# A change to a kernel

A Trainium2 kernel in Tile. Each change is traced through the code before it is run; then its result is given, and at the end why.

## The inputs

From the reference program:

~~~python
D_MODEL = 1024
BATCH = 1
SEQ = 256
DEPTH = 2
HEAD_DIM = 64
ATTN_HEADS_PER_GROUP = 8
DILATED_GROUPS = ((128, 1), (512, 4), (2048, 16))
N_GROUPS = 3
ATTN_QKV_WIDTH = N_GROUPS * ATTN_HEADS_PER_GROUP * HEAD_DIM
ATTN_OUT_WIDTH = ATTN_HEADS_PER_GROUP * HEAD_DIM
ROPE_THETA = 10000.0
BAND_BLOCK = 128
LRU_WIDTH = D_MODEL
LRU_BLOCKS = 16
LRU_BLOCK_DIM = LRU_WIDTH // LRU_BLOCKS
LRU_CONV_WIDTH = 4
LRU_C = 8.0
CONV_WIDTH = D_MODEL
CONV_KERNEL = 31
MLP_HIDDEN = 4 * D_MODEL
N_BRANCHES = 3
N_IN = 3 * ATTN_QKV_WIDTH + 2 * LRU_WIDTH + 2 * CONV_WIDTH + N_BRANCHES * D_MODEL
IN_SPLITS = (ATTN_QKV_WIDTH, 2 * ATTN_QKV_WIDTH, 3 * ATTN_QKV_WIDTH,
             3 * ATTN_QKV_WIDTH + LRU_WIDTH, 3 * ATTN_QKV_WIDTH + 2 * LRU_WIDTH,
             3 * ATTN_QKV_WIDTH + 2 * LRU_WIDTH + 2 * CONV_WIDTH)
EPS = 1e-6
NEG_INF = -1e30
kernel_name = 'hybrid_dilated_attn_rglru_conformer_gated_trunk'
~~~

The reference program's inputs, by name, type and shape:

~~~text
x: float32 [1, 256, 1024]
positions: int32 [1, 256]
norm_mix_pre: float32 [2, 1024]
norm_mix_post: float32 [2, 1024]
norm_mlp_pre: float32 [2, 1024]
norm_mlp_post: float32 [2, 1024]
w_in: float32 [2, 1024, 11776]
w_o_attn: float32 [2, 512, 1024]
lru_conv_w: float32 [2, 4, 1024]
lru_conv_b: float32 [2, 1024]
lru_wa: float32 [2, 16, 64, 64]
lru_ba: float32 [2, 1024]
lru_wx: float32 [2, 16, 64, 64]
lru_bx: float32 [2, 1024]
lru_lambda: float32 [2, 1024]
w_o_lru: float32 [2, 1024, 1024]
conv_dw_w: float32 [2, 31, 1024]
conv_dw_b: float32 [2, 1024]
conv_ln_g: float32 [2, 1024]
conv_ln_b: float32 [2, 1024]
w_o_conv: float32 [2, 1024, 1024]
w_out: float32 [2, 1024, 1024]
w_mlp_up: float32 [2, 1024, 4096]
w_mlp_down: float32 [2, 4096, 1024]
~~~

## The kernel

This version passes the check below.

~~~python
from contextlib import ExitStack
import concourse.bass as bass
import concourse.tile as tile
from concourse import mybir
from concourse._compat import with_exitstack
F32 = mybir.dt.float32
F32R = mybir.dt.float32r
I32 = mybir.dt.int32
AF = mybir.ActivationFunctionType
OP = mybir.AluOpType
P = 128
T = 256
D = 1024
L = 2
H = 8
NTAP = 31
EPS = 1e-6
CHUNK = 2048
HALF = CHUNK // 2
TAP0, BA, BX, LNG, LNB = 0, 248, 256, 264, 272
NHALF = 280
CW, CB, LAM, DWB = 280, 312, 320, 328
NPAR = 336
C_M0, C_M1, C_INV = 0, 384, 1152
NCONST = 1153
TWO_PI_BIG = (25856.0, -120.0, -0.0732421875, 0.0002593994140625, 9.98377799987793e-07,
              -2.7066562324762344e-09)
TWO_PI = (6.283203125, -1.7814338207244873e-05, -3.4824552130885422e-09)
ROUND = 12582912.0
PI = 3.14159250
def chunk_plan():
    q0, k0, v0, lx0, lg0, gl0, br0 = 0, 1536, 3072, 4608, 5632, 6656, 8704
    plan = []
    def ws(name, mat, c0, c1=None):
        plan.append((name, "ws", mat, (c0, c0 + P if c1 is None else c1)))
    def qk(j):
        for g in range(3):
            for nm, base in (("q", q0), ("k", k0)):
                plan.append((f"{nm}{g}{j}", "rope", "w_in", base + g * 512 + j * 256))
    def v():
        for g in range(3):
            for kb in range(2):
                plan.append((f"v{g}{kb}", "as", "w_in", (kb, v0 + g * 512)))
    for i in range(8):
        ws(f"glu{i}", "w_in", gl0 + i * P, gl0 + D + i * P)
        if i % 2 == 1:
            ws(f"lx{i // 2}", "w_in", lx0 + (i // 2) * 256)
    for j in range(4):
        ws(f"lg{j}", "w_in", lg0 + j * 256)
    qk(0)
    for j in range(4):
        ws(f"gb{j}", "w_in", br0 + D + j * 256)
        ws(f"ob{j}", "w_o_lru", j * 256)
    v()
    qk(1)
    for n in ("ga", "gc"):
        for j in range(4):
            ws(f"{n}{j}", "w_in", br0 + (0 if n == "ga" else 2 * D) + j * 256)
    for c in range(2):
        plan.append((f"oa{c}", "oa", "w_o_attn", c * 512))
    for j in range(4):
        ws(f"oc{j}", "w_o_conv", j * 256)
    for c in range(2):
        for kb in range(2):
            plan.append((f"wo{c}{kb}", "as", "w_out", (kb, c * 512)))
    for kb in range(9):
        if kb < 8:
            ws(f"up{2 * kb}", "w_mlp_up", (2 * kb) * 256)
            ws(f"up{2 * kb + 1}", "w_mlp_up", (2 * kb + 1) * 256)
        if kb > 0:
            for c in range(2):
                plan.append((f"dn{kb - 1}{c}", "as", "w_mlp_down", (kb - 1, c * 512)))
    return plan
PLAN = chunk_plan()
NCH = len(PLAN)
CIDX = {p[0]: i for i, p in enumerate(PLAN)}
NSLOT = 28
NRAW = 3
NHI = 4
LATENCY = {"PE": 200, "ACT": 220, "DVE": 260, "POOL": 200, "DMA": 150}
SAME = {"PE": 0, "ACT": 110, "DVE": 60, "POOL": 60, "DMA": 0}
DMA_RATE = 0.36
DMA_DELAY = 2000
class Buf:
    def __init__(self, sch, pool, shape, dt, tag, name):
        self.sch, self.pool, self.shape, self.dt, self.tag, self.name = sch, pool, shape, dt, tag, name
        self.t = None
        self.log = []
        self.left = 0
        self.held = False
    def __getitem__(self, idx):
        if not isinstance(idx, tuple):
            idx = (idx,)
        reg, n = [], 1
        for i, d in enumerate(self.shape):
            e = idx[i] if i < len(idx) else slice(None)
            if isinstance(e, int):
                reg.append((e, e + 1))
            else:
                lo, hi, _ = e.indices(d)
                reg.append((lo, hi))
            if i:
                n *= reg[-1][1] - reg[-1][0]
        return View(self, tuple(reg), n, lambda t: t[idx])
    def all(self):
        return self[tuple(slice(None) for _ in self.shape)]
class View:
    def __init__(self, buf, reg, n, fn):
        self.buf, self.reg, self.n, self.fn = buf, reg, n, fn
    def map(self, f, n=None):
        g = self.fn
        return View(self.buf, self.reg, self.n if n is None else n, lambda t: f(g(t)))
    def f32(self):
        return self.map(lambda a: a.bitcast(F32))
    def ap(self):
        b = self.buf
        if b.t is None:
            b.t = b.pool.tile(list(b.shape), b.dt, tag=b.tag, name=b.name, bufs=b.sch.cap[b.tag])
        return self.fn(b.t)
    @property
    def psum(self):
        return self.buf.tag in ("mm", "tp", "sc")
class Op:
    __slots__ = ("eng", "cost", "fn", "bufs", "preds", "succs", "soft", "npred", "prio", "ready", "table", "idx",
                 "order")
def overlap(a, b):
    return all(x[0] < y[1] and y[0] < x[1] for x, y in zip(a, b))
class Sched:
    def __init__(self):
        self.ops, self.cap = [], {}
    def buf(self, pool, shape, dt, tag, name, cap):
        self.cap[tag] = cap
        return Buf(self, pool, tuple(shape), dt, tag, name)
    def op(self, eng, cost, fn, reads, writes, table=None):
        o = Op()
        o.eng, o.cost, o.fn, o.table, o.idx = eng, cost, fn, table, len(self.ops)
        o.succs, o.soft, o.bufs, o.order = [], [], [], []
        preds = set()
        for v, w in [(v, False) for v in reads] + [(v, True) for v in writes]:
            b = v.buf
            for reg, pw, p in b.log:
                if p is not o and (w or pw) and overlap(reg, v.reg):
                    preds.add(p)
            if b not in o.bufs:
                o.bufs.append(b)
                b.left += 1
        for v, w in [(v, False) for v in reads] + [(v, True) for v in writes]:
            v.buf.log.append((v.reg, w, o))
        o.preds = preds
        for p in preds:
            p.succs.append(o)
        self.ops.append(o)
        return o
    def follow(self, a, b):
        a.order.append(b)
        b.preds = b.preds | {a}
    def before(self, a, b):
        a.soft.append(b)
    def run(self):
        import heapq
        def lat(p, e):
            if p.eng == "DMA":
                return DMA_DELAY
            return SAME[e] if p.eng == e else LATENCY[p.eng]
        indeg = {}
        for o in self.ops:
            indeg[o] = 0
        nxt = {o: [(s, lat(o, s.eng)) for s in o.succs] + [(s, 0) for s in o.order] + [(s, 0) for s in o.soft]
               for o in self.ops}
        for o in self.ops:
            for s, _ in nxt[o]:
                indeg[s] += 1
        topo = [o for o in self.ops if indeg[o] == 0]
        for o in topo:
            for s, _ in nxt[o]:
                indeg[s] -= 1
                if indeg[s] == 0:
                    topo.append(s)
        assert len(topo) == len(self.ops), "cycle"
        for o in reversed(topo):
            o.prio = o.cost + max((q + s.prio for s, q in nxt[o]), default=0)
        engines = ("PE", "ACT", "DVE", "POOL", "DMA")
        ready = {e: [] for e in engines}
        free = {e: 0 for e in engines}
        room = dict(self.cap)
        table = None
        events = []
        for o in self.ops:
            o.npred = len(o.preds)
            o.ready = 0
            if o.npred == 0:
                heapq.heappush(events, (0, o.idx, "r", o))
        emitted, now, left = [], 0, len(self.ops)
        while left:
            while events and events[0][0] <= now:
                _, _, kind, o = heapq.heappop(events)
                if kind == "r":
                    heapq.heappush(ready[o.eng], (-o.prio, o.idx, o))
                elif kind == "f":
                    for b in o.bufs:
                        b.left -= 1
                        if b.left == 0:
                            room[b.tag] += 1
            for e in engines:
                if free[e] > now or not ready[e]:
                    continue
                skipped, pick = [], None
                while ready[e]:
                    item = heapq.heappop(ready[e])
                    o = item[2]
                    need = {}
                    for b in o.bufs:
                        if not b.held:
                            need[b.tag] = need.get(b.tag, 0) + 1
                    if all(room[t] >= k for t, k in need.items()):
                        pick = o
                        break
                    skipped.append(item)
                for item in skipped:
                    heapq.heappush(ready[e], item)
                if pick is None:
                    continue
                o = pick
                for b in o.bufs:
                    if not b.held:
                        b.held = True
                        room[b.tag] -= 1
                cost = o.cost
                if o.table is not None and o.table != table:
                    table = o.table
                    cost += 1280
                free[e] = now + cost
                emitted.append(o)
                left -= 1
                heapq.heappush(events, (now + cost, o.idx, "f", o))
                heapq.heappush(events, (now + cost, o.idx, "w", o))
                for s in o.order:
                    s.npred -= 1
                    s.ready = max(s.ready, now + cost)
                    if s.npred == 0:
                        heapq.heappush(events, (s.ready, s.idx, "r", s))
                for s in o.succs:
                    s.npred -= 1
                    s.ready = max(s.ready, now + cost + lat(o, s.eng))
                    if s.npred == 0:
                        heapq.heappush(events, (s.ready, s.idx, "r", s))
            if not left:
                break
            later = [f for f in free.values() if f > now]
            if events:
                later.append(max(events[0][0], now))
            later = [t for t in later if t > now or (events and events[0][0] <= now)]
            if not later:
                print(sorted(b.name for b in {b for o in self.ops for b in o.bufs} if b.held and b.left and b.tag == "s2"))
            assert later, ("no progress", room, [(e, ready[e][0][2].bufs[-1].name) for e in engines if ready[e]])
            now = min(later)
        self.span = now
        for o in emitted:
            o.fn()
@with_exitstack
def trunk_kernel(ctx: ExitStack, tc: tile.TileContext, x_d, pos_d, w_d, lruw_d, par_d, gain_d, const_d, id_d, out_d):
    nc = tc.nc
    cp = ctx.enter_context(tc.tile_pool(name="cp", bufs=1))
    wp = ctx.enter_context(tc.tile_pool(name="wp", bufs=1))
    sp = ctx.enter_context(tc.tile_pool(name="sp", bufs=1))
    pp = ctx.enter_context(tc.tile_pool(name="pp", bufs=1, space=bass.MemoryType.PSUM))
    S = Sched()
    def keep(name, shape, dt=F32):
        return S.buf(cp, shape, dt, name, name, 1)
    def slot(name, dt=F32, shape=(P, 2, T)):
        return S.buf(sp, shape, dt, "s2", name, NSLOT)
    def mm_ps(name, shape=(P, 2, T)):
        return S.buf(pp, shape, F32, "mm", name, 4)
    def tp_ps(name, shape=(P, 4, P)):
        return S.buf(pp, shape, F32, "tp", name, 2)
    def stat(name):
        return S.buf(sp, (P, 1), F32, "st", name, 32)
    def aps(*xs):
        return sum(isinstance(x, View) for x in xs)
    def val(x):
        return x.ap() if isinstance(x, View) else x
    def views(*xs):
        return [x for x in xs if isinstance(x, View)]
    TABLE = {AF.Exp: "e", AF.Tanh: "e", AF.Sqrt: "q", AF.Sin: "s"}
    def act(out, in_, func, scale=1.0, bias=0.0, accum=None):
        cost = 0.833 * in_.n + (51 if in_.psum else 93) + 93 * aps(scale, bias) + (95 if accum else 0)
        def fn():
            if func is AF.Copy and not isinstance(scale, View) and scale == 1.0:
                nc.scalar.copy(out.ap(), in_.ap())
                return
            kw = {}
            if isinstance(bias, View) or bias != 0.0:
                kw["bias"] = val(bias)
            if accum is not None:
                kw["accum_out"] = accum.ap()
            nc.scalar.activation(out.ap(), in_.ap(), func, scale=val(scale), **kw)
        return S.op("ACT", cost, fn, [in_] + views(scale, bias), [out] + views(accum), TABLE.get(func))
    def tt(out, a, b, op):
        return S.op("DVE", 1.042 * out.n + 68,
                    lambda: nc.vector.tensor_tensor(out=out.ap(), in0=a.ap(), in1=b.ap(), op=op), [a, b], [out])
    def stt(out, a, s, b, op0, op1):
        return S.op("DVE", 1.042 * out.n + 68 + 61 * aps(s),
                    lambda: nc.vector.scalar_tensor_tensor(out=out.ap(), in0=a.ap(), scalar=val(s), in1=b.ap(),
                                                           op0=op0, op1=op1), [a, b] + views(s), [out])
    def ts(out, a, s1, op0, s2=None, op1=None):
        rate = 1.042 if a.psum or out.psum else 0.521
        def fn():
            kw = {} if op1 is None else {"op1": op1}
            nc.vector.tensor_scalar(out=out.ap(), in0=a.ap(), scalar1=val(s1), scalar2=val(s2), op0=op0, **kw)
        return S.op("DVE", rate * out.n + 68 + 61 * aps(s1, s2), fn, [a] + views(s1, s2), [out])
    def recip(out, a):
        return S.op("DVE", 8.3 * out.n + 68, lambda: nc.vector.reciprocal(out=out.ap(), in_=a.ap()), [a], [out])
    def dma(eng, out, in_, nbytes, after=()):
        def fn():
            o = out.ap() if isinstance(out, View) else out
            i = in_.ap() if isinstance(in_, View) else in_
            eng.dma_start(out=o, in_=i)
        return S.op("DMA", max(nbytes / DMA_RATE / 1e3, 350), fn, views(in_), views(out))
    def memset(out, v):
        return S.op("POOL", 60 + 0.5 * out.n, lambda: nc.gpsimd.memset(out.ap(), v), [], [out])
    def matmuls(items):
        cost = 0
        reads, writes, seen = [], [], set()
        for out, lhs, rhs, start, stop in items:
            n = rhs.n
            cost += n * 0.4266 if lhs.buf.dt == F32R else n * 1.69
            for v, l in ((lhs, reads), (rhs, reads), (out, writes)):
                k = (id(v.buf), v.reg, l is writes)
                if k not in seen:
                    seen.add(k)
                    l.append(v)
        def fn():
            for out, lhs, rhs, start, stop in items:
                nc.tensor.matmul(out.ap(), lhsT=lhs.ap(), rhs=rhs.ap(), start=start, stop=stop)
        return S.op("PE", cost, fn, reads, writes)
    def transposes(items):
        def fn():
            for out, a in items:
                nc.tensor.transpose(out.ap(), a.ap(), ident.all().ap())
        return S.op("PE", 109 * len(items), fn, [a for _, a in items] + [ident.all()], [o for o, _ in items])
    last_main = [None]
    def main(items, *more):
        for it in (items,) + more:
            o = matmuls(it)
            if last_main[0] is not None:
                S.follow(last_main[0], o)
            last_main[0] = o
        return o
    def split(hi, lo, src, scale=None):
        if scale is None:
            act(hi, src, AF.Copy)
            tt(lo, src, hi.f32(), OP.subtract)
        else:
            act(hi, src, AF.Copy, scale=scale)
            stt(lo, src, scale, hi.f32(), OP.mult, OP.subtract)
    prepped = {}
    used = [0, 0]
    def weights(l, name):
        c = CIDX[name]
        assert c == used[l], (name, c, used[l])
        used[l] += 1
        nm = f"{name}_{l}"
        raw = S.buf(wp, (P, CHUNK), F32, "raw", f"raw_{nm}", NRAW)
        dma(nc.sync, raw.all(), w_d[l * NCH + c], CHUNK * P * 4)
        out = []
        for s in range(2):
            hi = S.buf(wp, (P, HALF), F32R, "whi", f"whi_{nm}{s}", NHI)
            lo = S.buf(wp, (P, HALF), F32R, "wlo", f"wlo_{nm}{s}", NHI)
            split(hi.all(), lo.all(), raw[:, s * HALF:(s + 1) * HALF])
            out.append((hi, lo))
        return out
    x_sb = keep("x_sb", (P, 2, D))
    ident = keep("ident", (P, P))
    const = keep("const", (P, NCONST))
    par = keep("par", (P, L, NPAR))
    parh = keep("parh", (P, L, NHALF))
    posi = keep("posi", (P, T), I32)
    ones = keep("ones", (P, P))
    nhalf = keep("nhalf", (P, 1))
    epsc = keep("epsc", (P, 1))
    halfpi = keep("halfpi", (P, 1))
    n4sp = keep("n4sp", (P, L, 8))
    p2sp = keep("p2sp", (P, L, 8))
    cosT = keep("cosT", (P, T))
    sinT = keep("sinT", (P, T))
    nsinT = keep("nsinT", (P, T))
    mask = [const[:, C_M0:C_M0 + 384], const[:, C_M1:C_M1 + 768]]
    invf = const[:, C_INV:C_INV + 1]
    def gain_bc(i, name, eng=None):
        g = S.buf(sp, (P, D), F32, "gb", name, 2)
        dma(eng or nc.gpsimd, g.all(), bass.AP(tensor=gain_d.tensor, offset=gain_d.offset + i * D,
                                               ap=[[0, P], [1, D]]), D * P * 4)
        return g
    def rstd_of(ss, name):
        v = stat(f"v_{name}")
        ts(v.all(), ss.all(), 1.0 / D, OP.mult, EPS, OP.add)
        r = stat(f"r_{name}")
        S.op("POOL", 480, lambda: nc.gpsimd.tensor_tensor(out=r.all().ap(), in0=v.all().ap(),
                                                          in1=nhalf.all().ap(), op=OP.pow),
             [v.all(), nhalf.all()], [r.all()])
        return r
    def alloc_h(name):
        hi = [S.buf(sp, (P, 4, T), F32R, "hh", f"hh_{name}_{b}", 2) for b in range(2)]
        lo = [S.buf(sp, (P, 4, T), F32R, "hl", f"hl_{name}_{b}", 2) for b in range(2)]
        return hi, lo
    def sumsq(src, name, scale=1.0):
        s = stat(f"ss_{name}")
        j = slot(f"jk_{name}", shape=(P, 512))
        act(j.all(), src, AF.Square, scale=scale, accum=s.all())
        return s
    def halves_rstd(s2, name):
        sm = stat(f"sm_{name}")
        tt(sm.all(), s2[0].all(), s2[1].all(), OP.add)
        return rstd_of(sm, name)
    def xhalf(t, c):
        return x_sb[:, t, c * 512:(c + 1) * 512]
    def half(g, c):
        return g[:, c * 512:(c + 1) * 512]
    def to_h(t, c, src, h, name):
        ps = tp_ps(f"pt_{name}{t}{c}")
        transposes([(ps[:, k, :], src[:, k * P:(k + 1) * P]) for k in range(4)])
        split(h[0][c][:, :, t * P:(t + 1) * P], h[1][c][:, :, t * P:(t + 1) * P], ps.all())
    def pre_norm(t, gain, h, name):
        r = halves_rstd([sumsq(xhalf(t, c), f"{name}{t}{c}") for c in range(2)], f"{name}{t}")
        for c in range(2):
            xn = slot(f"xn_{name}{t}{c}", shape=(P, 512))
            stt(xn.all(), xhalf(t, c), r.all(), half(gain, c), OP.mult, OP.mult)
            to_h(t, c, xn, h, name)
    def hk(h, k, sl=slice(None)):
        return h[0][k // 4][:, k % 4, sl], h[1][k // 4][:, k % 4, sl]
    def pk(hs, ls, k, sl=slice(None)):
        return hs[k // 2][:, k % 2, sl], ls[k // 2][:, k % 2, sl]
    def gained(acc, gain, c, name, scale=None):
        m = slot(name, shape=(P, 512))
        if scale is None:
            tt(m.all(), acc, half(gain, c), OP.mult)
        else:
            stt(m.all(), acc, scale, half(gain, c), OP.mult, OP.mult)
        return m
    def add_residual(t, c, m, r):
        stt(xhalf(t, c), m.all(), r.all(), xhalf(t, c), OP.mult, OP.add)
    memset(nhalf.all(), -0.5)
    dma(nc.sync, x_sb[:, 0, :], x_d[0:P, :], D * P * 4)
    g_pre0 = gain_bc(0, "g_pre0", nc.sync)
    dma(nc.sync, x_sb[:, 1, :], x_d[P:2 * P, :], D * P * 4)
    dma(nc.gpsimd, posi.all(), bass.AP(tensor=pos_d.tensor, offset=pos_d.offset, ap=[[0, P], [1, T]]), P * T * 4)
    dma(nc.gpsimd, ident.all(), id_d, P * P * 4)
    dma(nc.gpsimd, const.all(), const_d, NCONST * P * 4)
    dma(nc.gpsimd, par.all(), par_d, L * NPAR * P * 4)
    memset(ones.all(), 1.0 / D)
    memset(epsc.all(), EPS)
    memset(halfpi.all(), 1.57079632679)
    h0 = alloc_h("mix0")
    for t in range(2):
        pre_norm(t, g_pre0, h0, "mix0")
    ts(parh.all(), par[:, :, :NHALF], 0.5, OP.mult)
    def softplus():
        lam = par[:, :, LAM:LAM + 8]
        ab, e, d, s, s2, acc = (keep(f"sp_{n}", (P, L, 8)).all() for n in ("ab", "e", "d", "s", "s2", "acc"))
        act(ab, lam, AF.Abs)
        act(e, ab, AF.Exp, scale=-1.0)
        ts(d, e, 2.0, OP.add)
        recip(d, d)
        tt(s, e, d, OP.mult)
        tt(s2, s, s, OP.mult)
        ts(acc, s2, 1.0 / 17, OP.mult, 1.0 / 15, OP.add)
        for k in range(13, 0, -2):
            tt(acc, acc, s2, OP.mult)
            ts(acc, acc, 1.0 / k, OP.add)
        stt(acc, acc, 2.0, s, OP.mult, OP.mult)
        ts(d, lam, -1.0, OP.mult, 0.0, OP.max)
        tt(acc, acc, d, OP.add)
        ts(n4sp.all(), acc, -4.0, OP.mult)
        ts(p2sp.all(), acc, 2.0, OP.mult)
    def rope_tables():
        r, nh, t4, nl, ra = (slot(f"rt_{n}", shape=(P, T)).all() for n in ("r", "nh", "t4", "nl", "ra"))
        S.op("DVE", 340, lambda: nc.vector.tensor_copy(r.ap(), posi.all().ap()), [posi.all()], [r])
        ts(r, r, invf, OP.mult)
        def nround(dst, src, k):
            ts(dst, src, k, OP.mult, ROUND, OP.add)
            ts(dst, dst, ROUND, OP.subtract)
        def sub(dst, n, c):
            stt(dst, n, -c, r, OP.mult, OP.add)
        inv2pi = 0.15915494309189535
        nround(nh, r, inv2pi / 4096.0)
        for c in TWO_PI_BIG[:3]:
            sub(r, nh, c)
        sub(t4, nh, TWO_PI_BIG[3])
        nround(nl, t4, inv2pi)
        sub(r, nl, TWO_PI[0])
        sub(r, nh, TWO_PI_BIG[3])
        sub(r, nl, TWO_PI[1])
        sub(r, nh, TWO_PI_BIG[4])
        sub(r, nl, TWO_PI[2])
        sub(r, nh, TWO_PI_BIG[5])
        nround(nl, r, inv2pi)
        sub(r, nl, TWO_PI[0])
        sub(r, nl, TWO_PI[1])
        ts(r, r, PI, OP.min, -PI, OP.max)
        act(sinT.all(), r, AF.Sin)
        stt(ra, r, -1.0, r, OP.mult, OP.max)
        act(cosT.all(), ra, AF.Sin, scale=-1.0, bias=halfpi.all())
        ts(nsinT.all(), sinT.all(), -1.0, OP.mult)
    rope_tables()
    softplus()
    def ws_items(ps, j, w, rhs, nk=8, pitch=P, off=0):
        hi, lo = w
        a, b = [], []
        for k in range(nk):
            s = slice(k * pitch + off, k * pitch + off + P)
            mh, ml = rhs(k)
            a.append((ps[:, j, :], hi[:, s], mh, k == 0, False))
            a.append((ps[:, j, :], hi[:, s], ml, False, False))
            b.append((ps[:, j, :], lo[:, s], mh, False, k == nk - 1))
        return a, b
    def ws_mm(ps, w, rhs):
        first = last_main[0]
        for j in range(2):
            main(*ws_items(ps, j, w[j], rhs))
    def as_items(accs, w, act_of, k0, kb, kend):
        for t in range(2):
            pass
    for l in range(L):
        if l == 0:
            h = h0
        hr = lambda k, h=h: hk(h, k)
        g_post = gain_bc(4 * l + 1, f"g_post{l}")
        merged = {}
        upad, cacc, taps = {}, {}, {}
        starts = {}
        def gemm(name, w, ps, rhs):
            n0 = len(S.ops)
            ws_mm(ps, w, rhs)
            starts[name] = S.ops[n0]
        def p1(buf, i):
            return buf[:, l, i:i + 1]
        def conv_pair(j):
            u2 = upad[j]
            c2 = slot(f"c{j}_{l}")
            cacc[j] = c2
            ops = []
            for s in range(2):
                i = 2 * j + s
                act(c2[:, s, :], u2[:, s, 30:30 + T], AF.Identity, scale=p1(parh, TAP0 + 240 + i),
                    bias=p1(par, DWB + i))
            for k in range(30):
                for s in range(2):
                    i = 2 * j + s
                    ops.append(stt(c2[:, s, :], u2[:, s, k:k + T], p1(parh, TAP0 + k * 8 + i), c2[:, s, :],
                                   OP.mult, OP.add))
            taps[j] = ops
        def glu(i):
            w = weights(l, f"glu{i}")
            ps = mm_ps(f"glu{i}_{l}")
            gemm(f"glu{i}", w, ps, hr)
            if i % 2 == 0:
                upad[i // 2] = S.buf(sp, (P, 2, 288), F32, "upad", f"upad{i}_{l}", 4)
                memset(upad[i // 2][:, :, 0:30], 0.0)
            u2 = upad[i // 2]
            th = slot(f"gth{i}_{l}", shape=(P, T))
            act(th.all(), ps[:, 1, :], AF.Tanh, scale=0.5)
            stt(u2[:, i % 2, 30:30 + T], th.all(), 1.0, ps[:, 0, :], OP.add, OP.mult)
            if i % 2 == 1:
                conv_pair(i // 2)
        lu, luh, lul, lru = {}, {}, {}, {}
        def lx(j):
            w = weights(l, f"lx{j}")
            ps = mm_ps(f"lx{j}_{l}")
            gemm(f"lx{j}", w, ps, hr)
            xp = S.buf(sp, (P, 2, 260), F32, "xp", f"xp{j}_{l}", 2)
            memset(xp[:, :, 0:3], 0.0)
            act(xp[:, :, 3:3 + T], ps.all(), AF.Copy)
            u = slot(f"lu{j}_{l}")
            for s in range(2):
                i = 2 * j + s
                act(u[:, s, :], ps[:, s, :], AF.Identity, scale=p1(par, CW + 24 + i), bias=p1(par, CB + i))
            for k in range(3):
                for s in range(2):
                    i = 2 * j + s
                    stt(u[:, s, :], xp[:, s, k:k + T], p1(par, CW + k * 8 + i), u[:, s, :], OP.mult, OP.add)
            lu[j] = u
            luh[j] = slot(f"luh{j}_{l}", F32R)
            lul[j] = slot(f"lul{j}_{l}", F32R)
            split(luh[j].all(), lul[j].all(), u.all())
        gel = {}
        def lg(j):
            w = weights(l, f"lg{j}")
            ps = mm_ps(f"lg{j}_{l}")
            gemm(f"lg{j}", w, ps, hr)
            q = slot(f"gq{j}_{l}")
            act(q.all(), ps.all(), AF.Square, scale=0.044715 ** 0.5)
            stt(q.all(), q.all(), 1.0, ps.all(), OP.add, OP.mult)
            act(q.all(), q.all(), AF.Tanh, scale=0.7978845608028654)
            g = slot(f"gel{j}_{l}")
            stt(g.all(), q.all(), 1.0, ps.all(), OP.add, OP.mult)
            gel[j] = g
        yh, yl = {}, {}
        def lru_gates(j):
            raw = slot(f"lwr{j}_{l}", shape=(P, 512))
            hi, lo = slot(f"lwh{j}_{l}", F32R, (P, 512)), slot(f"lwl{j}_{l}", F32R, (P, 512))
            S.follow(starts[f"lx{max(j, 1)}"], dma(nc.gpsimd, raw.all(), lruw_d[4 * l + j], 512 * P * 4))
            split(hi.all(), lo.all(), raw.all())
            if j == 0:
                lru["sq"] = S.buf(sp, (P, 4, 2, T), F32, "sq", f"sq_{l}", 1)
            sq = lru["sq"]
            psr = mm_ps(f"psr{j}_{l}")
            psi = mm_ps(f"psi{j}_{l}")
            for o, ps in ((0, psr), (2, psi)):
                it = []
                for s in range(2):
                    c = (o + s) * P
                    uh, ul = luh[j][:, s, :], lul[j][:, s, :]
                    it += [(ps[:, s, :], hi[:, c:c + P], uh, True, False),
                           (ps[:, s, :], hi[:, c:c + P], ul, False, False),
                           (ps[:, s, :], lo[:, c:c + P], uh, False, True)]
                m = main(it)
                starts[f"lru{j}"] = m
            thr = slot(f"thr{j}_{l}")
            thi = slot(f"thi{j}_{l}")
            a = slot(f"a{j}_{l}")
            for s in range(2):
                i = 2 * j + s
                act(thr[:, s, :], psr[:, s, :], AF.Tanh, scale=0.5, bias=p1(parh, BA + i))
            for s in range(2):
                i = 2 * j + s
                act(thi[:, s, :], psi[:, s, :], AF.Tanh, scale=0.5, bias=p1(parh, BX + i))
            for s in range(2):
                i = 2 * j + s
                act(a[:, s, :], thr[:, s, :], AF.Exp, scale=p1(n4sp, i), bias=p1(n4sp, i))
                act(sq[:, j, s, :], thr[:, s, :], AF.Tanh, scale=p1(p2sp, i), bias=p1(p2sp, i))
            stt(thi.all(), thi.all(), 1.0, lu[j].all(), OP.add, OP.mult)
            stt(thi.all(), a.all(), 1.0, thi.all(), OP.add, OP.mult)
            lru["a", j], lru["b", j] = a, thi
        def lru_scan():
            sq = lru["sq"]
            act(sq.all().map(lambda t: t.rearrange("p a b t -> p (a b t)")),
                sq.all().map(lambda t: t.rearrange("p a b t -> p (a b t)")), AF.Sqrt)
            for j in range(4):
                b = lru["b", j]
                a = lru["a", j]
                tt(b.all(), b.all(), sq[:, j], OP.mult)
                for s in range(2):
                    av, bv = a[:, s, :], b[:, s, :]
                    S.op("DVE", 460, lambda av=av, bv=bv: nc.vector.tensor_tensor_scan(
                        bv.ap(), av.ap(), bv.ap(), 0.0, OP.mult, OP.add), [av, bv], [bv])
                tt(b.all(), b.all(), gel[j].all(), OP.mult)
                yh[j] = slot(f"yh{j}_{l}", F32R)
                yl[j] = slot(f"yl{j}_{l}", F32R)
                split(yh[j].all(), yl[j].all(), b.all(), 0.25)
        vt = {}
        def as_part(acc, xh, xl, hi, lo, k, start, stop):
            s = slice(k * 512, (k + 1) * 512)
            return [(acc.all(), xh, hi[:, s], start, False), (acc.all(), xl, hi[:, s], False, False),
                    (acc.all(), xh, lo[:, s], False, stop)]
        def vproj(g):
            acc = [mm_ps(f"v{g}{t}_{l}", (P, 512)) for t in range(2)]
            for kb in range(2):
                w = weights(l, f"v{g}{kb}")
                for q in range(2):
                    it = []
                    for kk in (4 * kb + 2 * q, 4 * kb + 2 * q + 1):
                        for t in range(2):
                            a, b = hk(h, kk, slice(t * P, (t + 1) * P))
                            it += as_part(acc[t], a, b, w[q][0], w[q][1], kk % 2, kk == 0, kk == 7)
                    m = main(it)
                    starts.setdefault(f"v{g}", m)
            for t in range(2):
                vt[g, t] = slot(f"vt{g}{t}_{l}", shape=(P, 512))
                act(vt[g, t].all(), acc[t].all(), AF.Copy)
        qk = {}
        def rope(nm, g, j):
            w = weights(l, f"{nm}{g}{j}")
            ps = mm_ps(f"{nm}{g}{j}_{l}")
            gemm(f"{nm}{g}{j}", w, ps, hr)
            t1 = slot(f"r1{nm}{g}{j}_{l}")
            t2 = slot(f"r2{nm}{g}{j}_{l}")
            tt(t1.all(), ps.all(), cosT.all().map(lambda a: a[:, None, :].to_broadcast([P, 2, T])), OP.mult)
            tt(t2[:, 0, :], ps[:, 1, :], nsinT.all(), OP.mult)
            tt(t2[:, 1, :], ps[:, 0, :], sinT.all(), OP.mult)
            tt(t1.all(), t1.all(), t2.all(), OP.add)
            qi = 0 if nm == "q" else 1
            for hh in range(4):
                hp = 2 * j + hh // 2
                if (hp, g) not in qk:
                    qk[hp, g] = slot(f"qk{hp}{g}_{l}")
                for ab in range(2):
                    p0 = (hh % 2) * 64 + ab * 32
                    d = qk[hp, g]
                    dv = View(d, ((p0, p0 + 32), (qi, qi + 1), (0, T)), T,
                              lambda t, p0=p0: t[p0:p0 + 32, qi, :])
                    dma(nc.sync if ab else nc.gpsimd, dv, t1[hh * 32:(hh + 1) * 32, ab, :], 32 * T * 4)
        PTt, pvps, oh, ol = {}, {}, {}, {}
        sm = {}
        def scores(hd, t, at):
            hp, r0 = hd // 2, (hd % 2) * 64
            nk = 128 * (t + 1)
            ps = S.buf(pp, (P, 1024), F32, "sc", f"sc{hd}{t}_{l}", 1)
            it = []
            for g in range(3):
                q = qk[hp, g]
                it.append((ps[:, g * nk:(g + 1) * nk], q[r0:r0 + 64, 0, t * P:(t + 1) * P], q[r0:r0 + 64, 1, 0:nk],
                           True, True))
            S.before(matmuls(it), starts[at])
            sb = S.buf(sp, (P, 768), F32, "sm", f"sm{hd}{t}_{l}", 3)
            s = sb[:, :3 * nk]
            mx, nm, ls, rl = (stat(f"{n}{hd}{t}_{l}") for n in ("mx", "nm", "ls", "rl"))
            pv = ps[:, :3 * nk]
            S.op("DVE", 1.042 * 3 * nk + 130, lambda: nc.vector.tensor_tensor_reduce(
                out=s.ap(), in0=pv.ap(), in1=mask[t].ap(), scale=1.0, scalar=-3.0e38, op0=OP.add, op1=OP.max,
                accum_out=mx.all().ap()), [pv, mask[t]], [s, mx.all()])
            S.op("ACT", 150, lambda: nc.scalar.mul(nm.all().ap(), mx.all().ap(), -0.125), [mx.all()], [nm.all()])
            act(s, s, AF.Exp, scale=0.125, bias=nm.all(), accum=ls.all())
            recip(rl.all(), ls.all())
            act(s, s, AF.Copy, scale=rl.all())
            sm[hd, t] = sb
        def p_transposes(hd, t):
            if t == 0:
                PTt[hd] = S.buf(sp, (P, 3, 3, P), F32, "pT", f"pT{hd}_{l}", 2)
            pT = PTt[hd]
            s = sm.pop((hd, t))
            if t == 0:
                ps = tp_ps(f"tpa{hd}_{l}")
                transposes([(ps[:, g, :], s[:, g * P:(g + 1) * P]) for g in range(3)])
                act(pT[:, :, 0, :], ps[:, 0:3, :], AF.Copy)
            else:
                for g0, ng in ((0, 2), (2, 1)):
                    ps = tp_ps(f"tpb{hd}{g0}_{l}")
                    transposes([(ps[:, 2 * g + kt, :], s[:, (2 * (g0 + g) + kt) * P:(2 * (g0 + g) + kt + 1) * P])
                                for g in range(ng) for kt in range(2)])
                    act(pT[:, g0:g0 + ng, 1:3, :],
                        ps[:, 0:2 * ng, :].map(lambda a: a.rearrange("p (g k) c -> p g k c", k=2)), AF.Copy)
        def pv(hd):
            hp, r0 = hd // 2, (hd % 2) * 64
            if hd % 4 == 0:
                pvps[hd // 4] = mm_ps(f"pv{hd}_{l}")
            b = pvps[hd // 4]
            pT = PTt.pop(hd)
            it = []
            c = slice(hd * 64, (hd + 1) * 64)
            for g in range(3):
                it.append((b[r0:r0 + 64, hp % 2, :], vt[g, 0][:, c],
                           pT[:, g, 0:2, :].map(lambda a: a.rearrange("p a b -> p (a b)")), g == 0, False))
                it.append((b[r0:r0 + 64, hp % 2, P:T], vt[g, 1][:, c], pT[:, g, 2, :], False, g == 2))
            matmuls(it)
            if hd % 4 == 3:
                n = hd // 4
                oh[n], ol[n] = slot(f"oh{n}_{l}", F32R), slot(f"ol{n}_{l}", F32R)
                split(oh[n].all(), ol[n].all(), b.all())
        def gate(nm, j):
            w = weights(l, f"{nm}{j}")
            ps = mm_ps(f"{nm}{j}_{l}")
            gemm(f"{nm}{j}", w, ps, hr)
            th = slot(f"th{nm}{j}_{l}")
            act(th.all(), ps.all(), AF.Tanh, scale=0.5)
            return th
        def merge(j, th, ps):
            if j not in merged:
                merged[j] = slot(f"mg{j}_{l}")
                stt(merged[j].all(), th.all(), 1.0, ps.all(), OP.add, OP.mult)
            else:
                stt(th.all(), th.all(), 1.0, ps.all(), OP.add, OP.mult)
                tt(merged[j].all(), merged[j].all(), th.all(), OP.add)
        def branch_out(gn, on, j, src_h, src_l):
            th = gate(gn, j)
            w = weights(l, f"{on}{j}")
            ps = mm_ps(f"{on}{j}_{l}")
            gemm(f"{on}{j}", w, ps, lambda k: pk(src_h, src_l, k))
            merge(j, th, ps)
        zh, zl = {}, {}
        def layer_norm():
            mu = mm_ps(f"mu_{l}", (P, T))
            for i in range(8):
                matmuls([(mu.all(), ones.all(), cacc[i // 2][:, i % 2, :], i == 0, i == 7)])
            mub = mu.all().map(lambda a: a[:, None, :].to_broadcast([P, 2, T]))
            sqs = {}
            for j in range(4):
                tt(cacc[j].all(), cacc[j].all(), mub, OP.subtract)
                sqs[j] = slot(f"csq{j}_{l}")
                act(sqs[j].all(), cacc[j].all(), AF.Square)
            var = mm_ps(f"var_{l}", (P, T))
            for i in range(8):
                matmuls([(var.all(), ones.all(), sqs[i // 2][:, i % 2, :], i == 0, i == 7)])
            sd = slot(f"csd_{l}", shape=(P, T))
            act(sd.all(), var.all(), AF.Sqrt, bias=epsc.all())
            rs = slot(f"crs_{l}", shape=(P, T))
            recip(rs.all(), sd.all())
            rsb = rs.all().map(lambda a: a[:, None, :].to_broadcast([P, 2, T]))
            for j in range(4):
                c = cacc[j]
                tt(c.all(), c.all(), rsb, OP.mult)
                z = slot(f"cz{j}_{l}")
                th = slot(f"cth{j}_{l}")
                for s in range(2):
                    i = 2 * j + s
                    act(z[:, s, :], c[:, s, :], AF.Identity, scale=p1(par, LNG + i), bias=p1(par, LNB + i))
                    act(th[:, s, :], c[:, s, :], AF.Tanh, scale=p1(parh, LNG + i), bias=p1(parh, LNB + i))
                stt(z.all(), th.all(), 1.0, z.all(), OP.add, OP.mult)
                zh[j], zl[j] = slot(f"zh{j}_{l}", F32R), slot(f"zl{j}_{l}", F32R)
                split(zh[j].all(), zl[j].all(), z.all(), 0.5)
        for i in range(8):
            glu(i)
            if i % 2 == 1:
                lx(i // 2)
        lru_gates(0)
        for j in range(4):
            lg(j)
            if j < 3:
                lru_gates(j + 1)
        lru_scan()
        for g in range(3):
            rope("q", g, 0)
            rope("k", g, 0)
        for j in range(4):
            branch_out("gb", "ob", j, yh, yl)
        for g in range(3):
            vproj(g)
        for g in range(3):
            rope("q", g, 1)
            rope("k", g, 1)
        ths = {}
        for n in ("ga", "gc"):
            for j in range(4):
                ths[n, j] = gate(n, j)
        where = ["q01", "k01", "q11", "k11", "q21", "k21", "ga0", "ga0"] + [f"{n}{j}" for n in ("ga", "gc")
                                                                            for j in range(4)]
        n = 0
        for hd in range(H):
            for t in range(2):
                scores(hd, t, where[n])
                n += 1
                p_transposes(hd, t)
            pv(hd)
        layer_norm()
        for j, at in enumerate(CONV_AT):
            for o in taps[j]:
                S.before(o, starts[at])
        mh, ml = {}, {}
        for c in range(2):
            w = weights(l, f"oa{c}")
            for j in (2 * c, 2 * c + 1):
                ps = mm_ps(f"oa{j}_{l}")
                for s in range(2):
                    main(*ws_items(ps, s, w[j % 2], lambda k: pk(oh, ol, k), 4, 256, s * P))
                merge(j, ths["ga", j], ps)
        for j in range(4):
            w = weights(l, f"oc{j}")
            ps = mm_ps(f"oc{j}_{l}")
            gemm(f"oc{j}", w, ps, lambda k: pk(zh, zl, k))
            merge(j, ths["gc", j], ps)
            mh[j], ml[j] = slot(f"mh{j}_{l}", F32R), slot(f"ml{j}_{l}", F32R)
            split(mh[j].all(), ml[j].all(), merged[j].all(), 0.5)
        g_mpre = gain_bc(4 * l + 2, f"g_mpre{l}")
        g12 = [slot(f"g12_{l}{c}", shape=(P, 512)) for c in range(2)]
        xg = {(t, c): slot(f"xg{t}{c}_{l}", shape=(P, 512)) for t in range(2) for c in range(2)}
        for c in range(2):
            S.follow(starts["oc1"], tt(g12[c].all(), half(g_post, c), half(g_mpre, c), OP.mult))
            for t in range(2):
                S.follow(starts["oc1"], tt(xg[t, c].all(), xhalf(t, c), half(g_mpre, c), OP.mult))
        def as_gemm(acc, w, src, k0, kend, ts_=(0, 1)):
            for q in range(2):
                it = []
                for kk in (k0 + 2 * q, k0 + 2 * q + 1):
                    for t in ts_:
                        a, b = src(kk, slice(t * P, (t + 1) * P))
                        it += as_part(acc[t], a, b, w[q][0], w[q][1], kk % 2, kk == 0, kk == kend)
                main(it)
        acc = {(t, c): mm_ps(f"wo{t}{c}_{l}", (P, 512)) for t in range(2) for c in range(2)}
        msrc = lambda k, sl: pk(mh, ml, k, sl)
        for kb in range(2):
            as_gemm([acc[0, 0], acc[1, 0]], weights(l, f"wo0{kb}"), msrc, 4 * kb, 7)
        w0 = weights(l, "wo10")
        w1 = weights(l, "wo11")
        h = alloc_h(f"mlp{l}")
        rs = {}
        for t in range(2):
            a1 = {t: acc[t, 1]}
            as_gemm(a1, w0, msrc, 0, 7, (t,))
            as_gemm(a1, w1, msrc, 4, 7, (t,))
        for t in range(2):
            nm = f"pm{l}{t}"
            s2, mg, mgg = [], [], []
            for c in range(2):
                s2.append(sumsq(acc[t, c].all(), f"{nm}{c}"))
                m = slot(f"mgg_{nm}{c}", shape=(P, 512))
                tt(m.all(), acc[t, c].all(), g12[c].all(), OP.mult)
                mgg.append(m)
            r = halves_rstd(s2, nm)
            for c in range(2):
                stt(mgg[c].all(), mgg[c].all(), r.all(), xg[t, c].all(), OP.mult, OP.add)
                to_h(t, c, mgg[c], h, f"mlp{l}")
            for c in range(2):
                mg.append(gained(acc[t, c].all(), g_post, c, f"mg_{nm}{c}"))
            for c in range(2):
                add_residual(t, c, mg[c], r)
            r2 = halves_rstd([sumsq(xhalf(t, c), f"x{nm}{c}") for c in range(2)], f"x{nm}")
            rs[t] = stat(f"rs{nm}")
            tt(rs[t].all(), r2.all(), r2.all(), OP.mult)
        hr = lambda k, h=h: hk(h, k)
        g_mpost = gain_bc(4 * l + 3, f"g_mpost{l}")
        if l + 1 < L:
            g_npre = gain_bc(4 * (l + 1), f"g_npre{l}")
        uh, ul = {}, {}
        usrc = lambda k, sl: pk(uh, ul, k, sl)
        def up(i):
            w = weights(l, f"up{i}")
            ps = tp_ps(f"up{i}_{l}", (P, 2, T))
            gemm(f"up{i}", w, ps, hr)
            r = slot(f"ur{i}_{l}")
            act(r.all(), ps.all(), AF.Relu)
            tt(r.all(), r.all(), r.all(), OP.mult)
            uh[i], ul[i] = slot(f"uh{i}_{l}", F32R), slot(f"ul{i}_{l}", F32R)
            split(uh[i].all(), ul[i].all(), r.all())
        for kb in range(8):
            up(2 * kb)
            up(2 * kb + 1)
            if kb == 0:
                continue
            if kb == 1:
                acc = {(t, c): mm_ps(f"dn{t}{c}_{l}", (P, 512)) for t in range(2) for c in range(2)}
            for c in range(2):
                as_gemm([acc[0, c], acc[1, c]], weights(l, f"dn{kb - 1}{c}"), usrc, 4 * (kb - 1), 31)
        w0 = weights(l, "dn70")
        w1 = weights(l, "dn71")
        if l + 1 < L:
            h = alloc_h(f"mix{l + 1}")
        for t in range(2):
            as_gemm({t: acc[t, 0]}, w0, usrc, 28, 31, (t,))
            as_gemm({t: acc[t, 1]}, w1, usrc, 28, 31, (t,))
        for t in range(2):
            nm = f"pd{l}{t}"
            s2, mg = [], []
            for c in range(2):
                s2.append(sumsq(acc[t, c].all(), f"{nm}{c}", rs[t].all()))
                mg.append(gained(acc[t, c].all(), g_mpost, c, f"mg_{nm}{c}", rs[t].all()))
            r = halves_rstd(s2, nm)
            for c in range(2):
                add_residual(t, c, mg[c], r)
                if l + 1 == L:
                    dma(nc.sync, out_d[t * P:(t + 1) * P, c * 512:(c + 1) * 512], xhalf(t, c), P * 2048)
            if l + 1 < L:
                pre_norm(t, g_npre, h, f"mix{l + 1}")
    with tc.manual_schedule():
        S.run()
CONV_AT = ("gb0", "v0", "q01", "ga2")
def kernel(**inputs):
    import numpy as np
    import concourse.bacc as bacc
    from concourse.bass_utils import run_bass_kernel_spmd
    f32 = np.float32
    a = {k: np.asarray(v) for k, v in inputs.items()}
    wst = np.zeros((L * NCH, P, CHUNK), f32)
    for l in range(L):
        for c, (name, kind, mat, arg) in enumerate(PLAN):
            dst = wst[l * NCH + c]
            if kind == "ws":
                d4 = dst.reshape(P, 2, 8, P)
                for j in range(2):
                    c0 = arg[j] if len(arg) == 2 else arg[0]
                    d4[:, j] = a[mat][l][:, c0:c0 + P].reshape(8, P, P).transpose(1, 0, 2)
            elif kind == "rope":
                blk = a[mat][l][:, arg:arg + 256].reshape(8, P, 4, 2, 32)
                dst.reshape(P, 2, 8, 4, 32)[...] = blk.transpose(1, 3, 0, 2, 4)
            elif kind == "oa":
                blk = a[mat][l][:, arg:arg + 512].reshape(4, P, 2, 256)
                dst.reshape(P, 2, 4, 256)[...] = blk.transpose(1, 2, 0, 3)
            elif kind == "as":
                kb, c0 = arg
                blk = a[mat][l][kb * 512:(kb + 1) * 512, c0:c0 + 512].reshape(4, P, 512)
                dst.reshape(P, 4, 512)[...] = blk.transpose(1, 0, 2)
    lruw = np.zeros((L, 4, P, 2, 2, P), f32)
    for l in range(L):
        for i in range(8):
            for o, m in ((0, "lru_wa"), (1, "lru_wx")):
                for b in range(2):
                    e = slice(b * 64, (b + 1) * 64)
                    lruw[l, i // 2, e, o, i % 2, e] = a[m][l][2 * i + b]
    par = np.zeros((P, L, NPAR), f32)
    def put(off, arr, n=1):
        par[:, :, off:off + 8 * n] = arr.reshape(L, n * 8, P).transpose(2, 0, 1)
    put(TAP0, a["conv_dw_w"], NTAP)
    put(BA, a["lru_ba"])
    put(BX, a["lru_bx"])
    put(LNG, a["conv_ln_g"])
    put(LNB, a["conv_ln_b"])
    put(CW, a["lru_conv_w"], 4)
    put(CB, a["lru_conv_b"])
    put(LAM, a["lru_lambda"])
    put(DWB, a["conv_dw_b"])
    gains = np.stack([a[n][l] for l in range(L)
                      for n in ("norm_mix_pre", "norm_mix_post", "norm_mlp_pre", "norm_mlp_post")])
    const = np.zeros((P, NCONST), f32)
    tt = np.arange(T)[:, None]
    ss = np.arange(T)[None, :]
    dist = tt - ss
    ok = [(dist >= 0) & (dist <= 128), (dist >= 0) & (dist % 4 == 0), (dist >= 0) & (dist % 16 == 0)]
    for g in range(3):
        m = np.where(ok[g], 0.0, -1e30).astype(f32)
        const[:, C_M0 + g * P:C_M0 + (g + 1) * P] = m[:P, :P]
        const[:, C_M1 + g * T:C_M1 + (g + 1) * T] = m[P:, :]
    const[:, C_INV] = (10000.0 ** (-np.arange(32) / 32.0)).astype(f32)[np.arange(P) % 32]
    arrays = {
        "x_in": np.ascontiguousarray(a["x"].reshape(T, D)),
        "pos_in": np.ascontiguousarray(a["positions"].reshape(1, T)),
        "w_in_stream": wst,
        "lruw_in": lruw.reshape(L * 4, P, 512),
        "par_in": par.reshape(P, L * NPAR),
        "gain_in": np.ascontiguousarray(gains),
        "const_in": const,
        "id_in": np.eye(P, dtype=f32),
    }
    nc = bacc.Bacc("TRN2", target_bir_lowering=False, num_devices=1)
    aps = {n: nc.dram_tensor(n, v.shape, mybir.dt.from_np(v.dtype), kind="ExternalInput").ap()
           for n, v in arrays.items()}
    out = nc.dram_tensor("out", (T, D), F32, kind="ExternalOutput").ap()
    with tile.TileContext(nc) as tc:
        trunk_kernel(tc, aps["x_in"], aps["pos_in"], aps["w_in_stream"], aps["lruw_in"],
                     aps["par_in"].rearrange("p (l n) -> p l n", l=L), aps["gain_in"], aps["const_in"],
                     aps["id_in"], out)
    r = run_bass_kernel_spmd(nc, [arrays], core_ids=[0])
    return r.results[0]["out"].reshape(1, T, D)
~~~

## The check

Each version is built for the chip and then run in the instruction-level simulator with its race detector on. The run must end, and the outputs must be finite and agree with the reference within bounds. A version can fail by a data race, a semaphore race, a deadlock, NaN or inf, wrong values, a read of memory that it has not written, or a refusal by the build. The simulator fills memory that was never written with NaN and refuses most reads of bytes that still belong to an earlier tile. Tile gives a tile its slot at its first write; tiles of one tag take their slots in the order in which the code first writes them, while other ready work may be reordered; a deadlock over slots is found when the kernel is built.

## Change 1, to the kernel above

~~~diff
--- before.py
+++ after.py
@@ -81,6 +81,7 @@
 SAME = {"PE": 0, "ACT": 110, "DVE": 60, "POOL": 60, "DMA": 0}
 DMA_RATE = 0.36
 DMA_DELAY = 2000
+RINGS = ("mm", "tp", "sc", "raw", "whi", "wlo", "upad", "xp", "sm", "pT")
 class Buf:
     def __init__(self, sch, pool, shape, dt, tag, name):
         self.sch, self.pool, self.shape, self.dt, self.tag, self.name = sch, pool, shape, dt, tag, name
@@ -88,6 +89,7 @@
         self.log = []
         self.left = 0
         self.held = False
+        self.uses = []
     def __getitem__(self, idx):
         if not isinstance(idx, tuple):
             idx = (idx,)
@@ -127,10 +129,13 @@
     return all(x[0] < y[1] and y[0] < x[1] for x, y in zip(a, b))
 class Sched:
     def __init__(self):
-        self.ops, self.cap = [], {}
-    def buf(self, pool, shape, dt, tag, name, cap):
+        self.ops, self.cap, self.rings = [], {}, {}
+    def buf(self, pool, shape, dt, tag, name, cap, ring=True):
         self.cap[tag] = cap
-        return Buf(self, pool, tuple(shape), dt, tag, name)
+        b = Buf(self, pool, tuple(shape), dt, tag, name)
+        if ring:
+            self.rings.setdefault(tag, []).append(b)
+        return b
     def op(self, eng, cost, fn, reads, writes, table=None):
         o = Op()
         o.eng, o.cost, o.fn, o.table, o.idx = eng, cost, fn, table, len(self.ops)
@@ -144,6 +149,7 @@
             if b not in o.bufs:
                 o.bufs.append(b)
                 b.left += 1
+                b.uses.append(o)
         for v, w in [(v, False) for v in reads] + [(v, True) for v in writes]:
             v.buf.log.append((v.reg, w, o))
         o.preds = preds
@@ -162,6 +168,11 @@
             if p.eng == "DMA":
                 return DMA_DELAY
             return SAME[e] if p.eng == e else LATENCY[p.eng]
+        for tag in RINGS:
+            ring, c = self.rings[tag], self.cap[tag]
+            for i in range(len(ring) - c):
+                for o in ring[i].uses:
+                    o.soft.append(ring[i + c].uses[0])
         indeg = {}
         for o in self.ops:
             indeg[o] = 0
@@ -269,8 +280,8 @@
         return S.buf(cp, shape, dt, name, name, 1)
     def slot(name, dt=F32, shape=(P, 2, T)):
         return S.buf(sp, shape, dt, "s2", name, NSLOT)
-    def mm_ps(name, shape=(P, 2, T)):
-        return S.buf(pp, shape, F32, "mm", name, 4)
+    def mm_ps(name, shape=(P, 2, T), ring=True):
+        return S.buf(pp, shape, F32, "mm", name, 4, ring)
     def tp_ps(name, shape=(P, 4, P)):
         return S.buf(pp, shape, F32, "tp", name, 2)
     def stat(name):
@@ -732,7 +743,7 @@
         def pv(hd):
             hp, r0 = hd // 2, (hd % 2) * 64
             if hd % 4 == 0:
-                pvps[hd // 4] = mm_ps(f"pv{hd}_{l}")
+                pvps[hd // 4] = mm_ps(f"pv{hd}_{l}", ring=False)
             b = pvps[hd // 4]
             pT = PTt.pop(hd)
             it = []
@@ -768,7 +779,7 @@
             merge(j, th, ps)
         zh, zl = {}, {}
         def layer_norm():
-            mu = mm_ps(f"mu_{l}", (P, T))
+            mu = mm_ps(f"mu_{l}", (P, T), False)
             for i in range(8):
                 matmuls([(mu.all(), ones.all(), cacc[i // 2][:, i % 2, :], i == 0, i == 7)])
             mub = mu.all().map(lambda a: a[:, None, :].to_broadcast([P, 2, T]))
@@ -777,7 +788,7 @@
                 tt(cacc[j].all(), cacc[j].all(), mub, OP.subtract)
                 sqs[j] = slot(f"csq{j}_{l}")
                 act(sqs[j].all(), cacc[j].all(), AF.Square)
-            var = mm_ps(f"var_{l}", (P, T))
+            var = mm_ps(f"var_{l}", (P, T), False)
             for i in range(8):
                 matmuls([(var.all(), ones.all(), sqs[i // 2][:, i % 2, :], i == 0, i == 7)])
             sd = slot(f"csd_{l}", shape=(P, T))
~~~

### Trace

1. The diff, hunk by hunk.
- `RINGS` names ten tags: mm, tp, sc, raw, whi, wlo, upad, xp, sm, pT.
- `Buf.uses` is a new list; `op` appends each op that touches the buffer.
- `Sched.buf` records buffers per tag in creation order unless `ring` is false.
- `run` adds soft edges from every use of `ring[i]` to the first use of `ring[i + c]`.
- `mm_ps` takes `ring`; `pv`, `mu` and `var` stay out of the mm ring.
No instruction, operand, shape, tile size or `bufs` count changes.

2. What a soft edge does. `o.soft` enters only `nxt`, hence `indeg`, `topo`, `assert len(topo) == len(self.ops), "cycle"` and `prio`. `npred` comes from `len(o.preds)`, and the event loop releases only `o.order` and `o.succs`. Two failures are therefore possible: a cycle that trips the assert, or new priorities that lead to `"no progress"` or a bad emit order. All ten tags are created with `ring` true at least once, and every ring buffer has a use, so the lookups succeed.

3. When can a cycle form? Data edges run forward in creation index. Backward edges are the new ring edges where a use of `ring[i]` is created after `ring[i+c].uses[0]`, plus the existing `S.before(matmuls(it), starts[at])`, `S.before(o, starts[at])` for taps. Each must be tested.

4. raw, whi, wlo. raw (cap 3) is used only inside `weights`, so its edges run forward. whi (cap 4) holds two buffers per chunk: the uses of chunk n point to the split of chunk n+2. At `w0 = weights(l, "wo10")`, `w1 = weights(l, "wo11")` exactly four are live, and their matmuls are all created before `up0` is loaded. `dn70`, `dn71` are alike. All forward.

5. mm, cap 4. The order is glu0, glu1, lx0, glu2, ..., lx3, psr0, psi0, lg0, psr1, psi1, lg1, ... All readers of each are created before the next buffer's matmul. `vproj` holds two at once. The four wo accumulators are ring neighbours; their last readers precede the dn accumulators' first matmuls, and `up` uses tp. The dn readers precede `glu0` of layer 1. Forward throughout; `pv`, `mu`, `var` are excluded.

6. tp (cap 2), upad (4), xp (2), sc (1), sm (3), pT (2). `to_h`, `p_transposes` and `up` each finish their uses before the next buffer is made. upad has four per layer, so its edges cross layers. `pv(hd)` is created before `pT{hd+2}` is first written. These are forward too, so a cycle must pass through a backward `before` edge.

7. The score edges. `where` gives n=0..5 → q01, k01, q11, k11, q21, k21; n=6,7 → ga0; n=8..15 → ga0..ga3, gc0..gc3, with n = 2·hd + t. A cycle needs a path from `starts[at]` to scores(n). Heads 0–3 read `qk[hp, g]` with hp 0, 1, written by the j=0 ropes. Heads 4–7 (n ≥ 8) need the j=1 ropes, up to k21, which precede ga0. Data alone closes nothing.

8. Can the ring chains reach a score matmul from a later GEMM? New predecessors of scores(n): through sc, the matmul and the `tensor_tensor_reduce` of n−1. That reduce is the first use of its `sm` buffer, so it follows all uses of sm(n−4), including that buffer's transposes. Those transposes are first users of tp buffers and follow the `act` copies of the tp buffer two back. Each copy into `pT{hd}` has, for t=0, a ring predecessor in `pv(hd−2)`. `pv` reads `vt` (vproj, before q01 in the main chain), earlier `pT`, and its own accumulator. The chain contains attention ops of smaller n, vproj, ropes and earlier tp users (the `mix` transposes), and what comes before these in the main chain.

9. Is any rope or vproj downstream of its target? For n ≤ 7 (heads 0–3) the ancestors include j=0 ropes, vproj and heads ≤ 3, none of them downstream of q01. For n ≥ 8 the ancestors include k21's rope DMAs, whose ancestors are k21's matmuls and weights. The split of k21 follows the whi uses of k11 (two chunks back is k11: order k11, q21, k21). All lie before ga0. Going the other way, ga0 onward feeds gate tanh, `oa`, `oc`, `wo`, and then the `mlp` transposes, which sit after all attention buffers in the tp ring. No path returns to a score matmul.

10. The tap edges: j=0..3 → gb0, v0, q01, ga2. Taps read upad (glu, memset) and `cacc`. upad's memset in layer 1 follows layer 0's taps. None descends from gb0 or later in the same layer. The `follow` edges from `starts["lx1"]` and `starts["oc1"]` run forward. The graph is acyclic, and the assert on `topo` holds.

11. Data order under the new priorities. An op is emitted only after all `preds`, which `op` builds from region overlap in program order; `emitted` remains a valid order of the dataflow, and Tile derives its semaphores from that order. One accumulation group interleaves with others only across distinct mm tiles: `mu` and `var` matmuls chain by overlapping writes, and `pv` for heads sharing a bank is one op each, chained on the PE. For heads 0 and 2 (same partitions, columns `hp % 2` 0 and 1) each group is issued whole within one `fn`, so the second `start` clears bits only after or before a complete group. Values are unaffected by order.

12. Slots. The scheduler takes a slot at first touch only if `room[t] >= k`, and frees it when `b.left == 0`. In `emitted`, each first write comes after all uses of some released tile, so at most `cap` tiles per tag are live at any point of program order. Whether Tile picks a free slot or a fixed rotation is not printed; the emit order respects the capacity.

13. Can the list scheduler itself stall? It is greedy: s2 (28 slots) or mm (4) could fill with buffers whose consumers need more room. For mm, main-chain GEMMs take buffers in order and their readers need only s2. `pv` holds one slot across four heads, and `mu`/`var` one each. The four wo accumulators need all four slots, but `wo00` depends on `mh`, which depends on `oa` and `oc`, hence on finished `pv`, `mu`, `var`. That closes mm. For whi, chunk n+2's split could overtake chunk n; the new edges raise the priority of the earlier chunk, which lowers this danger. For s2, the peak around attention holds about 12 `qk`, 6 `vt`, 4 `merged`, 4 `cacc`, and up to 8 `ths`, so 28 is tight. The new edges raise the priority of ops that free ring buffers, both attention and rope readers. Whether s2 jams depends on the simulated timing and cannot be run by hand; no printed line forces it.

14. Weighing. No cycle was found, the instructions are the same, and `s.npred` gates every data dependence. The riskiest point is the reordered first write into s2 and mm slots, bounded by `if all(room[t] >= k for t, k in need.items())`. A residual `"no progress"` stall is possible but not shown. The forecast is a pass.

Verdict before the run: it passes the check (chance of passing: 72 in 100).

### Result

The version read memory that it had not written, or went out of bounds.

~~~text
RuntimeError: Attempt to read data for sbuf tensor wlo_ob3_01_2452 (id: 305) accessed memory that's potentially conflicting with
  - wlo_ob2_01_2212 (line 120, id: 289)
~~~

## Trying a fix

The message names a read of `wlo_ob3_01_2452` (id 305) in bytes of `wlo_ob2_01_2212` (id 289, line 120). These are the half-1 low weights of `ob3` and `ob2`, four wlo buffers apart. `main` follows the high matmuls with the low ones; both write `ps[:, 1, :]`, so the first is already in the second's `preds`. `follow` keeps one set entry but adds an `order` edge beside the `succs` edge. With the high matmuls and `lo` subtract outstanding, `npred` is 2; emitting the high matmuls subtracts 2, and the low matmuls can precede the subtract. Change 1's `o.soft.append(ring[i + c].uses[0])` alters priorities, which exposes this older miscount. One predecessor must count once. Mending `follow` covers every caller, including consecutive accumulation pieces in `as_gemm` and `vproj`, and leaves the new ring edges intact.

~~~diff
--- before.py
+++ after.py
@@ -159,6 +159,7 @@
         return o
     def follow(self, a, b):
-        a.order.append(b)
-        b.preds = b.preds | {a}
+        if a not in b.preds:
+            a.order.append(b)
+            b.preds = b.preds | {a}
     def before(self, a, b):
         a.soft.append(b)
~~~

Each predecessor now decrements `npred` exactly once, so the low matmuls cannot be emitted before the subtract that writes their weights. Dropped order edges duplicate existing data edges, so no cycle is added, and tile counts and space stay the same. Correct waiting changes simulated times and slot holding; a stall in the 28 s2 slots or another hidden order fault remains possible, but the exact miscount makes a pass likely. Chance of passing: 87 in 100.

The patched version passed the check.

The pass bears out the double count: the single `if` was the whole patch. It cures the fault. The `order` edges it drops duplicate `succs` edges, so no needed order is lost, no overlap is given up, and every ring edge of the change stays. The code shows no other place to mend, since `follow` is the one writer of `order`. The patched version was not run on a chip.

## Why change 1 failed

The rule, that `npred` must equal the number of releases an op receives, comes from the two `s.npred -= 1` loops. Before the change only modelled timing protected these lines: the subtract had to be picked before the low matmuls, which could be picked as soon as the high matmuls (16 × 256 × 0.4266 ≈ 1747) ended. Which VectorE work delayed it is not run. A chip would multiply stale low weight halves too, since the read is issued before its writer (size of error not run).

The trace in hindsight. Step 11 went wrong: "An op is emitted only after all `preds`". Its "`emitted` remains a valid order of the dataflow" and "Values are unaffected by order" rest on that and fall with it. Step 14 repeated it: "`s.npred` gates every data dependence". Step 2 had noted that `npred` is `len(o.preds)` and that both `o.order` and `o.succs` release, but did not ask whether one op could stand in both lists. Setting `b.preds = b.preds | {a}` beside the two decrement loops, for the pair built by `ws_items`, would have shown it.

Step 11's "chained on the PE" is also false: `pv` calls `matmuls`, not `main`, and heads 0 and 2 write disjoint regions. Step 13's `s2` figures sum to 34, above 28, so they cannot all be live together; "tight" left that unresolved. The stall it feared occurred in neither the failing nor the patched version. Step 13's "their readers need only s2" is false as well: the `stt` in `glu` writes `upad` and the `act` in `lx` writes `xp`.

Steps 3 to 10 were right that there is no cycle, with two slips that do not change this. Step 3 lists the tap edges as backward, but the taps are created in `glu`, before `gb0`, `v0`, `q01` and `ga2`, so those edges run forward. Step 5's "All readers of each are created before the next buffer's matmul" fails for `psr`, whose tanh reads are created after the `psi` matmul; the ring edge reaches four buffers on, so it still runs forward.

To carry over. When a change alters only the priorities of a hand-written list scheduler, check that each op's predecessor count equals the number of decrements it receives, above all where an ordering edge joins two ops that already share a data edge.
